# A change to a kernel

A Trainium2 kernel in Tile. Each change is traced through the code before it is run; then its result is given, and at the end why.

## The inputs

From the reference program:

~~~python
D_MODEL = 1024
BATCH = 1
SEQ = 256
DEPTH = 2
CTX_LEN = 256
GRID_W = 64
CONV_DIM = 512
CONV_K = 31
NA_HEADS = 8
HEAD_DIM = 64
NA_DIM = NA_HEADS * HEAD_DIM
NA_KH_MAX = 8
NA_KW = 16
ROPE_THETA = 10000.0
FFN_DIM = 2816
FFN_CONV_K = 3
N_BRANCH = 2
EPS = 1e-6
GLU_END = 2 * CONV_DIM
QKV_END = GLU_END + 3 * NA_DIM
IN_DIM = QKV_END + N_BRANCH * D_MODEL
N_MIXERS = 2
SB_HEADS = 16
SB_HEAD_DIM = D_MODEL // SB_HEADS
Q_BLOCK = 128
D_RNN = (D_MODEL * 5) // 4
LRU_BLOCKS = 10
LRU_BLOCK_W = D_RNN // LRU_BLOCKS
CONV_W = 4
LRU_C = 8.0
D_FF = ((8 * D_MODEL // 3 + 127) // 128) * 128
N_SUB = 3
MACARON_W = 0.5
N_SB_LAYERS = (DEPTH + 1) // 2
N_LRU_LAYERS = DEPTH // 2
_drawn_inputs = setup_inputs
def setup_inputs(seed=0):
    out = dict(first_inputs(seed))
    for name, value in second_inputs(seed + 1).items():
        if name != "x":
            out[name + "_2"] = value
    return out
def setup_inputs(seed=0):
    import zlib
    import numpy as np
    out = dict(_drawn_inputs(seed))
    spreads = {}
    factors = {'norm1_g': 8.0,
     'conv_dw_b': 6.096,
     'conv_ln_g': 8.0,
     'conv_ln_b': 8.0,
     'na_rpb': 8.0,
     'norm2_g': 5.443,
     'ffn_dw_b': 4.849,
     'lru_b_r_2': 7.524,
     'lru_b_i_2': 3.331,
     'final_norm_g_2': 2.803}
    for name, (base, spread) in spreads.items():
        noise = np.random.default_rng([zlib.crc32(name.encode()), seed]).standard_normal(out[name].shape)
        drawn = base * np.exp(spread * noise) if base else spread * noise
        out[name] = jnp.asarray(drawn.astype(out[name].dtype))
    for name, factor in factors.items():
        out[name] = (out[name] * factor).astype(out[name].dtype)
    return out
~~~

## The kernel

This version passes the check below. Parts that the changes do not touch are left out, as marked.

~~~python
import math
from contextlib import ExitStack
import numpy as np
import concourse.bass as bass
import concourse.tile as tile
from concourse import mybir
from concourse._compat import with_exitstack
F32 = mybir.dt.float32
F32R = mybir.dt.float32r
AF = mybir.ActivationFunctionType
ALU = mybir.AluOpType
AX = mybir.AxisListType
P = 128
D = 1024
T = 256
KD = 8
FFN = 2816
KF = 22
CK = 31
CPAD = 15
UW = T + 2 * CPAD
RNN = 1280
KR = 10
EPS = 1e-6
NEG = -1.0e30
N_HALVES = 562
FILL_NS = 15000
LZ = 4
LE = 4
# ... lines 30 to 35 left out
C_ID, C_ONE, C_R, C_U, C_TRI, C_COS, C_SIN = 0, 128, 256, 384, 512, 640, 896
NC_COLS = 1152
_VEC = [
    ("c", 8), ("c_ctx", 8), ("c_2", 8),
    ("b_ada", 96), ("mod_b", 144),
    ("norm1_g", 16), ("norm2_g", 16), ("final_norm_g", 8),
    ("norm_g_2", 48), ("final_norm_g_2", 8),
    ("conv_dw", 248), ("conv_dw_b", 8), ("conv_ln_g", 8), ("conv_ln_b", 8),
# ... lines 44 to 46 left out
VO = {}
# ... lines 48 to 51 left out
NV_COLS = _o
class Weights:
    AHEAD_LOAD = 2
    AHEAD_SPLIT = 2
    on_dve = 0
    def __init__(self, nc, pool_raw, pool_hl, dram):
        self.nc, self.pr, self.ph, self.dram = nc, pool_raw, pool_hl, dram
        self.pos = 0
        self.order = []
        self.raw = {}
        self.hl = {}
        self.n_load = 0
        self.n_head = 0
        self.n_split = 0
        self.heads = {}
    def load_to(self, i):
        while self.n_load <= min(i, N_HALVES - 1):
            t = self.pr.tile([P, 1024], F32, tag="raw", name="raw")
            self.nc.sync.dma_start(out=t, in_=self.dram[self.n_load])
            self.raw[self.n_load] = t
            self.n_load += 1
    def head_to(self, i):
        while self.n_head <= min(i, N_HALVES - 1):
            self.load_to(self.n_head)
            h = self.ph.tile([P, 1024], F32R, tag="whi", name="whi", bufs=4)
            if self.on_dve and self.n_head % self.on_dve == 0:
                self.nc.vector.tensor_copy(h, self.raw[self.n_head])
            else:
                self.nc.scalar.copy(h, self.raw[self.n_head])
            self.heads[self.n_head] = h
            self.n_head += 1
    def split_to(self, i):
        while self.n_split <= min(i, N_HALVES - 1):
            self.head_to(self.n_split + 1)
            r = self.raw.pop(self.n_split)
            h = self.heads.pop(self.n_split)
            l = self.ph.tile([P, 1024], F32R, tag="wlo", name="wlo")
            self.nc.vector.tensor_tensor(l, r, h.bitcast(F32), op=ALU.subtract)
            self.hl[self.n_split] = (h, l)
            self.n_split += 1
            self.load_to(self.n_split + self.AHEAD_LOAD - 1)
    def block(self, key, r0, c0, n=1):
        half, o = divmod(self.pos, 8)
        assert o + n <= 8
        self.split_to(half + self.AHEAD_SPLIT)
        if o == 0:
            self.hl.pop(half - 1, None)
        h, l = self.hl[half]
        self.order.append((key, r0, c0, n))
        self.pos += n
        s = slice(o * P, (o + n) * P)
        return h[:, s], l[:, s]
@with_exitstack
def two_block_kernel(ctx: ExitStack, tc: tile.TileContext, order, xT_d, ctxT_d, wst, mv, vec_d, cst_d, rpb_d, wri_d, out_d):
    nc = tc.nc
    V, S, PE, G = nc.vector, nc.scalar, nc.tensor, nc.gpsimd
    one = ctx.enter_context(tc.tile_pool(name="one", bufs=1))
    praw = ctx.enter_context(tc.tile_pool(name="praw", bufs=3))
    phl = ctx.enter_context(tc.tile_pool(name="phl", bufs=3))
    pada = ctx.enter_context(tc.tile_pool(name="pada", bufs=4))
    ptmp = ctx.enter_context(tc.tile_pool(name="ptmp", bufs=8))
    psml = ctx.enter_context(tc.tile_pool(name="psml", bufs=6))
    pslot = ctx.enter_context(tc.tile_pool(name="pslot", bufs=1))
    pps = ctx.enter_context(tc.tile_pool(name="pps", bufs=5, space=bass.MemoryType.PSUM))
    cst = one.tile([P, NC_COLS], F32, name="cst")
    vec = one.tile([P, NV_COLS], F32, name="vec")
    xT = one.tile([P, KD, 2 * T], F32, name="xT")
    csil = one.tile([P, 24], F32, name="csil")
    crep = one.tile([P, 2, KD, 2, 16], F32, name="crep")
    mod = one.tile([P, 30 + 12, KD], F32, name="mod")
    eps_c = one.tile([P, 1], F32, name="eps_c")
    am = one.tile([P, 16, KD], F32, name="am")
    ident, ones = cst[:, C_ID:C_ID + P], cst[:, C_ONE:C_ONE + P]
    rmat, umat = cst[:, C_R:C_R + P], cst[:, C_U:C_U + P]
    cos_t, sin_t = cst[:, C_COS:C_COS + T], cst[:, C_SIN:C_SIN + T]
    def vcol(name, i, n=1):
        return vec[:, VO[name] + i:VO[name] + i + n]
    class Slots:
        def __init__(self, first, w, dt=F32):
            self.first, self.w, self.dt, self.t = first, w, dt, {}
        def __getitem__(self, i):
            per = 512 // self.w
            s = i // per
            if self.first + s >= 24:
                if not self.t:
                    self.t[0] = wide()
                return self.t[0][:, i * self.w:i * self.w + self.w]
            if s not in self.t:
                n = f"s{self.first + s}"
                self.t[s] = pslot.tile([P, 512], self.dt, tag=n, name=n)
            o = i % per * self.w
            return self.t[s][:, o:o + self.w]
    def wide():
        return pslot.tile([P, 2288], F32, tag="wide", name="wide")
    def tmp(w=512, dt=F32):
        return ptmp.tile([P, 512], dt, tag="tmp", name="tmp")[:, :w]
    def psum():
        return pps.tile([P, 512], F32, tag="ps", name="ps")
    def po():
        return pps.tile([P, 512], F32, tag="po", name="po", bufs=1)
    h_hi = h_lo = pbig = None
    ssq = one.tile([P, 2 * T], F32, name="ssq")
    rstd = one.tile([P, 2 * T], F32, name="rstd")
    def open_block(stack, n_tok):
        nonlocal h_hi, h_lo, pbig
        b = n_tok // T
        p = stack.enter_context(tc.tile_pool(name=f"blk{b}", bufs=1))
        h_hi = p.tile([P, KD, 2 * T + 2], F32R, name=f"h_hi{b}")
        h_lo = p.tile([P, KD, 2 * T], F32R, name=f"h_lo{b}")
        pbig = stack.enter_context(tc.tile_pool(name=f"pbig{b}", bufs=2))
    W = Weights(nc, praw, phl, wst)
    order.append(W)
    mvq = []
    bg = []
    def pump(ns):
        while ns > 0 and bg:
            try:
                cost = next(bg[0])
            except StopIteration:
                bg.pop(0)
                continue
            if not cost:
                break
            ns -= cost
    def finish(g):
        for _ in g:
            pass
        for lst in (bg, mvq):
            if g in lst:
                lst.remove(g)
    ada_loaded = {}
    ada_next = [2 * KD]
    def ada_first():
        for g in range(2):
            for k in range(KD):
                for h in range(2):
                    n = (g * KD + k) * 2 + h
                    if n < 24:
                        t = pslot.tile([P, 512], F32, tag=f"s{n}", name=f"s{n}")
                    elif n < 28:
                        if n == 24:
                            wd = wide()
                        t = wd[:, 512 * (n - 24):512 * (n - 23)]
                    else:
                        t = tmp()
                    nc.sync.dma_start(out=t, in_=mv[g, k, :, 512 * h:512 * h + 512])
                    ada_loaded[g * KD + k, h] = t
    def ada_load(n):
        while ada_next[0] < min(n, 30 * KD):
            g, k = divmod(ada_next[0], KD)
            t = pada.tile([P, 1024], F32, tag="ada", name="ada")
            nc.sync.dma_start(out=t, in_=mv[g, k])
            for h in range(2):
                ada_loaded[ada_next[0], h] = t[:, 512 * h:512 * h + 512]
            ada_next[0] += 1
    def matvec(g, cset, jobs):
        q = pps.tile([P, 512], F32, tag="mv", name="mv", bufs=2)
        for k in range(0, KD, 2):
            n = g * KD + k
            if g > 1:
                ada_load(n + 4)
            for e in range(2):
                for h in range(2):
                    r = 64 * h + 32 * e
                    PE.matmul(
                        q[r:r + 32, :], lhsT=crep[:, cset, k + e].rearrange("p a b -> p (a b)"),
                        rhs=ada_loaded.pop((n + e, h)), start=k == 0, stop=k == KD - 2,
                    )
            if g > 1:
                ada_load(n + 6)
            yield 900
        while fin:
            finalize()
        rows = pada.tile([P, 512], F32, tag="rows", name="rows", bufs=1)
        S.copy(rows, q)
        fin.append((g, rows, jobs))
    def finalize():
        g, rows, jobs = fin.pop(0)
        q = psum()
        for j in range(4):
            PE.transpose(q[:, j * P:j * P + P], rows[:, j * P:j * P + P], ident)
        qv = q.rearrange("p (j h e x) -> p h e j x", j=4, h=2, e=2)
        for v, slot, bcol in jobs:
            m = mod[:, slot, :].rearrange("p (h j) -> p h j", h=2)
            b = vec[:, bcol:bcol + KD].rearrange("p (h j) -> p h j", h=2)
            V.tensor_tensor(m, qv[:, :, 0, :, 16 * v], b, op=ALU.add)
            V.tensor_tensor(m, qv[:, :, 1, :, 16 * v], m, op=ALU.add)
    fin = []
    mv_tasks = {}
    for l in range(2):
        for j in range(6):
            jobs = [(0, l * 6 + j, VO["b_ada"] + 48 * l + 8 * j)]
            if l == 0 or j < 2:
                jobs.append((1, 30 + (j if l == 0 else 6 + j), VO["b_ada"] + 48 * l + 8 * j))
            mv_tasks[l * 6 + j] = matvec(l * 6 + j, 0, jobs)
    for l in range(2):
        for j in range(9):
            s = 12 + 9 * l + j
            mv_tasks[s] = matvec(s, 1, [(0, s, VO["mod_b"] + 72 * l + 8 * j)])
    def fill(steps):
        while steps > 0 and mvq:
            try:
                if next(mvq[0]):
                    steps -= 1
            except StopIteration:
                mvq.pop(0)
    hooks = []
    deferred = []
    now = [0]
    since = [0]
    def after(n, fn):
        deferred.append((now[0] + n, fn))
    def run_deferred():
        for d in [d for d in deferred if d[0] <= now[0]]:
            deferred.remove(d)
            d[1]()
    def finish_deferred():
        while deferred:
            now[0] += 1
            run_deferred()
    def tick(pe_ns):
        now[0] += 1
        run_deferred()
        if fin:
            finalize()
        if hooks:
            try:
                next(hooks[0])
            except StopIteration:
                hooks.pop(0)
        since[0] += pe_ns
        if since[0] > FILL_NS:
            since[0] -= FILL_NS
            fill(1)
    def drain_hooks():
        while hooks:
            tick(0)
    def need(*slots):
        for s in slots:
            finish(mv_tasks[s])
            while any(f[0] <= s for f in fin):
                finalize()
    ss_last = [None]
    def ss_add(k, t0, t1):
        x = xT[:, k, t0:t1]
        if k == 0:
            S.activation(ssq[:, t0:t1], x, AF.Square)
        elif k == KD - 1:
            ss_last[0] = tmp(t1 - t0)
            S.activation(ss_last[0], x, AF.Square)
        else:
            q = tmp(t1 - t0)
            S.activation(q, x, AF.Square)
            V.tensor_tensor(ssq[:, t0:t1], ssq[:, t0:t1], q, op=ALU.add)
    def rsqrt(y, q, n, width):
        S.activation(y, q, AF.Abs_reciprocal_sqrt, scale=1.0 / width, bias=eps_c)
        v, t = tmp(n), tmp(n)
        V.tensor_scalar(v, q, -0.5 / width, -0.5 * EPS, op0=ALU.mult, op1=ALU.add)
        V.tensor_tensor(t, y, y, op=ALU.mult)
        V.tensor_tensor(t, t, v, op=ALU.mult)
        V.scalar_tensor_tensor(y, t, 1.5, y, op0=ALU.add, op1=ALU.mult)
    def rstd_of(t0, t1, steps=3):
        n = t1 - t0
        fill(1)
        q = psum()
        PE.matmul(q[:, :n], lhsT=ones, rhs=ssq[:, t0:t1], start=True, stop=False)
        PE.matmul(q[:, :n], lhsT=ones, rhs=ss_last[0], start=False, stop=True)
        fill(steps - 1)
        rsqrt(rstd[:, t0:t1], q[:, :n], n, D)
    lazy = []
    def norm_split(segs):
        assert not lazy
        g = norm_tiles(segs)
        lazy.extend([lambda: next(g, None)] * (KD + 1))
    def norm_tiles(segs):
        rests = []
        def rest(k, t0, t1, hp, s):
            V.scalar_tensor_tensor(
                h_lo[:, k, t0:t1], hp, s, h_hi[:, k, t0:t1].bitcast(F32), op0=ALU.add, op1=ALU.subtract
            )
        for k in range(KD):
            for t0, t1, a, sh in segs:
                hp = tmp(t1 - t0)
                V.scalar_tensor_tensor(
                    hp, xT[:, k, t0:t1], a[:, k:k + 1], rstd[:, t0:t1], op0=ALU.mult, op1=ALU.mult
                )
                s = sh[:, k:k + 1]
                S.activation(h_hi[:, k, t0:t1], hp, AF.Identity, bias=s)
                if len(rests) == len(segs):
                    rest(*rests.pop(0))
                rests.append((k, t0, t1, hp, s))
            if k < KD - 1:
                yield
        yield
        for r in rests:
            rest(*r)
    early = []
    n_early = [0]
    def norm_early(sc, sh, g):
        slot = 4 + 2 * (n_early[0] % 2)
        n_early[0] += 1
        a = scaled(slot, sc, g)
        hi, lo = h_hi[:, :, 2 * T], h_hi[:, :, 2 * T + 1]
        S.copy(hi, sh)
        V.tensor_tensor(lo, sh, hi.bitcast(F32), op=ALU.subtract)
        early.append((a, sh))
    def early_tile(k):
        a = early[0][0][:, k:k + 1]
        hi = h_hi[:, k, T:2 * T]
        S.activation(hi, xT[:, k, :T], AF.Copy, scale=a)
        V.scalar_tensor_tensor(h_lo[:, k, T:2 * T], xT[:, k, :T], a, hi.bitcast(F32), op0=ALU.mult, op1=ALU.subtract)
    def proj_early(key, cols, n, evac, pump_ns, n_early=8):
        def mm(q, k, c):
            wh, wl = W.block(key, k * P, c)
            PE.matmul(q[:, :T + 2], lhsT=wh, rhs=h_hi[:, k, T:], start=k == 0, stop=False)
            PE.matmul(q[:, :T], lhsT=wh, rhs=h_lo[:, k, T:], start=False, stop=False)
            PE.matmul(q[:, :T + 2], lhsT=wl, rhs=h_hi[:, k, T:], start=False, stop=k == KD - 1)
        def late(q, r):
            b = psml.tile([P, 1], F32, tag="eb", name="eb")
            V.tensor_reduce(b, q[:, T:T + 2], axis=AX.X, op=ALU.add)
            V.tensor_tensor(r, q[:, :T], rstd[:, :T], op=ALU.mult)
            return b
        part = cols[:4]
        qs = [psum() for _ in part]
        for k in range(KD):
            if k == 2:
                rstd_of(0, T, 0)
                norm_split([(0, T) + early.pop()])
            if k >= LZ and lazy:
                lazy.pop(0)()
            for q, c in zip(qs, part):
                mm(q, k, c)
        er = pbig.tile([P, 4, T], F32, tag="pt", name="pt")
# ... lines 385 to 387 left out
        def evacs():
            for t in todo:
                evac(*t)
                yield
        hooks.append(evacs())
        for j, c in enumerate(cols[4:n_early]):
            q = psum()
            for k in range(KD):
                mm(q, k, c)
                if k % LE == 2 and lazy:
                    lazy.pop(0)()
            tick(2600)
            r = tmp(T)
            evac(c, r, late(q, r))
        while lazy:
            lazy.pop(0)()
        proj(key, cols[n_early:], range(KD), hrhs(0, T), T, evac, pump_ns)
    def scaled(slot, sc, g):
        a = am[:, slot]
        V.scalar_tensor_tensor(a, sc, 1.0, g, op0=ALU.add, op1=ALU.mult)
        return a
    def mm3(q, wb, rh, rl, start, stop):
        wh, wl = wb
        PE.matmul(q, lhsT=wh, rhs=rh, start=start, stop=False)
        PE.matmul(q, lhsT=wh, rhs=rl, start=False, stop=False)
        PE.matmul(q, lhsT=wl, rhs=rh, start=False, stop=stop)
    def proj(key, cols, ks, rhs, n, evac, pump_ns, r0=0, group=1):
        i = 0
        while i < len(cols):
            part = cols[i:i + group]
            i += len(part)
            ns = len(part) * len(ks) * 3 * n * 0.425
            qs = [psum() for _ in part]
            for j, k in enumerate(ks):
                for _ in range(2 if j == 0 else 1):
                    if lazy:
                        lazy.pop(0)()
                for q, c in zip(qs, part):
                    rh, rl = rhs(k)
                    mm3(q[:, :n], W.block(key, r0 + k * P, c), rh, rl, j == 0, j == len(ks) - 1)
                if group > 1 and not lazy:
                    pump(pump_ns * group / len(ks))
            if group == 1:
                pump(pump_ns)
            for c, q in zip(part, qs):
                evac(c, q)
            tick(ns)
            group = 1
    def hrhs(t0, t1):
        return lambda k: (h_hi[:, k, t0:t1], h_lo[:, k, t0:t1])
    def split_out(hi, lo, src):
        S.copy(hi, src)
        after(1, lambda: V.tensor_tensor(lo, src, hi.bitcast(F32), op=ALU.subtract))
    def seg_view(ap, ns):
        return ap.rearrange("p (s t) -> p s t", s=ns)
    def mixer1(l, first_group):
        n_tok = 2 * T if l == 0 else T
        ns = n_tok // T
        pz = 2500 if l == 0 else PZ1
        key = ("w_in", l)
        upad = wide()[:, :4 * ns * UW].rearrange("p (i s t) -> p i s t", s=ns, t=UW)
        cacc = Slots(0, n_tok)
        qT, kT, vt = Slots(4, 512), Slots(8, 512), Slots(12, 512)
        a_hi, a_lo = Slots(16, n_tok, F32R), Slots(20, n_tok, F32R)
        c_hi, c_lo = Slots(12, n_tok, F32R), Slots(0, n_tok, F32R)
        m_st, m_lo, m_hi = Slots(4, n_tok), Slots(4 if l == 0 else 8, n_tok, F32R), Slots(16, n_tok, F32R)
        for z in (slice(0, CPAD), slice(CPAD + T, UW)):
            V.memset(upad[:, :, :, z], 0.0)
        pend = {}
        glu_done = [0]
        def glu_evac(c, q):
            if c < 512:
                pend[c] = q
                return
            sg = tmp(n_tok)
            S.activation(sg, q[:, :n_tok], AF.Sigmoid)
            i = (c - 512) // P
            V.tensor_tensor(
                upad[:, i, :, CPAD:CPAD + T], seg_view(pend.pop(c - 512)[:, :n_tok], ns), seg_view(sg, ns), op=ALU.mult
            )
            glu_done[0] += 1
        def conv_task():
            for i in range(0, 4, 2):
                while i + 2 > glu_done[0]:
                    yield 0
                for t in range(CK):
                    for j in (i, i + 1):
# ... lines 475 to 482 left out
        cols = [c for i in range(4) for c in (P * i, 512 + P * i)]
        conv = conv_task()
        bg.insert(0, conv)
        proj(key, cols, range(KD), hrhs(0, n_tok), n_tok, glu_evac, pz, group=4 if first_group else 1)
        def rope(dst):
            yield
            rp = psum()
            PE.matmul(rp[:, :T], lhsT=rmat, rhs=dst, start=True, stop=True)
            t1 = tmp(T)
            V.tensor_tensor(t1, rp[:, :T], sin_t, op=ALU.mult)
            t2 = tmp(T)
            V.tensor_tensor(t2, dst, cos_t, op=ALU.mult)
            V.tensor_tensor(dst, t1, t2, op=ALU.add)
        def q_evac(c, q):
            i = (c - 1024) // P
            S.activation(qT[i][:, :n_tok], q[:, :n_tok], AF.Copy, scale=0.125)
            hooks.append(rope(qT[i][:, :T]))
        def k_evac(c, q):
            i = (c - 1536) // P
            S.copy(kT[i], q)
            hooks.append(rope(kT[i][:, :T]))
# ... lines 504 to 525 left out
        def load_bias(n):
            if n < 8:
                tag = ("s18", "s22", "s19", "s23")[n % 4]
                bias[n] = pslot.tile([P, 512], F32, tag=tag, name=tag)
                _, i, qc = units[n]
                nc.sync.dma_start(
                    out=bias[n].rearrange("p (e t) -> p e t", e=2),
                    in_=rpb_d[l, 2 * i:2 * i + 2, qc].rearrange("e p t -> p e t"),
                )
        def scores(u):
# ... lines 536 to 551 left out
            for q in qs:
                mx = psml.tile([P, 1], F32, tag="mx", name="mx")
                V.tensor_reduce(mx, q[:, :w], axis=AX.X, op=ALU.max, negate=True)
                mxs.append(mx)
            for e, q in enumerate(qs):
                p = tmp(w)
                sm = psml.tile([P, 1], F32, tag="sm", name="sm", bufs=8)
                S.activation(p, q[:, :w], AF.Exp, bias=mxs[e], accum_out=sm)
                probs[u, e] = p, sm
        def scale(u):
            rcs = []
            for e in range(2):
                rc = psml.tile([P, 1], F32, tag="rc", name="rc")
                V.reciprocal(rc, probs[u, e][1])
                rcs.append(rc)
            p = probs[u, 0][0]
            S.activation(p, p, AF.Copy, scale=rcs[0])
            p = probs[u, 1][0]
            V.tensor_scalar(p, p, rcs[1], None, op0=ALU.mult)
        def turn(u):
            kind, i, qc = u
            for e in range(2):
                p, _ = probs.pop((u, e))
                q = psum()
                for c in range(4 if kind == 0 else 2):
                    PE.transpose(q[:, c * P:c * P + P], p[:, c * P:c * P + P], ident)
                turned[u, e] = q
        def keep(u):
            kind, i, qc = u
            nch = 4 if kind == 0 else 2
            for e in range(2):
                q = turned.pop((u, e))
                if qc == 0:
                    pts[kind, i, e] = pbig.tile([P, 4, T], F32, tag="pt", name="pt")
                copy = S.copy if e == 0 else V.tensor_copy
                copy(pts[kind, i, e][:, :nch, qc * P:qc * P + P], q[:, :nch * P].rearrange("p (c q) -> p c q", q=P))
# ... lines 588 to 620 left out
        def gate_evac(c, q):
            S.activation(gt[(c - 2560) // P % len(gt)], q[:, :n_tok], AF.Sigmoid)
        def na_evac(c, q):
            j = c // P
            V.tensor_tensor(m_st[j], q[:, :n_tok], gt[j % 4], op=ALU.mult)
# ... lines 626 to 631 left out
            def chan_sum(src):
                t = tmp(n_tok)
                V.tensor_tensor(t, src(0), src(1), op=ALU.add)
                V.tensor_tensor(t, t, src(2), op=ALU.add)
                V.tensor_tensor(t, t, src(3), op=ALU.add)
                return t
# ... lines 638 to 668 left out
        def cv_evac(c, q):
            j = c // P
            t = tmp(n_tok)
            V.tensor_tensor(t, q[:, :n_tok], gt[j], op=ALU.mult)
            t2 = tmp(n_tok)
            V.tensor_tensor(t2, t, m_st[j], op=ALU.add)
            split_out(m_hi[j], m_lo[j], t2)
# ... lines 676 to 690 left out
    def residual(gates):
        def evac(c, q):
            j = c // P
            for t0, t1, g in gates:
                V.scalar_tensor_tensor(
                    xT[:, j, t0:t1], q[:, t0:t1], g[:, j:j + 1], xT[:, j, t0:t1], op0=ALU.mult, op1=ALU.add
                )
            ss_add(j, gates[0][0], gates[-1][1])
            if early:
                early_tile(j)
        return evac
    def conv_ffn(l):
        n_tok = 2 * T if l == 0 else T
# ... lines 704 to 707 left out
        def buffer():
            if l == 0:
                return tmp(n_tok)
            if not ring:
                wd = wide()
                ring.extend(wd[:, T * i:T * i + T] for i in range(8))
                more = Slots(22, T)
                ring.extend(more[i] for i in range(4))
            ring.append(ring.pop(0))
            return ring[-1]
        u_hi = u_lo = None
        pend = {}
        def up_evac(c, q, bias=None):
            nonlocal u_hi, u_lo
            i = c // P
# ... lines 723 to 729 left out
            def taps():
                tv, qv = seg_view(t, ns), seg_view(q[:, :n_tok], ns)
                V.scalar_tensor_tensor(
                    tv[:, :, 1:], qv[:, :, :T - 1], w[0], tv[:, :, 1:], op0=ALU.mult, op1=ALU.add
                )
                V.scalar_tensor_tensor(
                    tv[:, :, :T - 1], qv[:, :, 1:], w[2], tv[:, :, :T - 1], op0=ALU.mult, op1=ALU.add
                )
# ... lines 738 to 745 left out
            def gate():
                S.activation(t, t, AF.Silu)
                if late:
                    after(1, product)
                else:
                    product()
            def product():
                V.tensor_tensor(t, t, a, op=ALU.mult)
            def split():
                split_out(uh[(i - 22) % nk], ul[(i - 22) % nk], t)
# ... lines 756 to 776 left out
            def down_evac(c, q):
                if hf == 22 // nk - 1:
                    return res(c, q)
                j = c // P
                for t0, t1, g in gates:
                    V.scalar_tensor_tensor(
                        xT[:, j, t0:t1], q[:, t0:t1], g[:, j:j + 1], xT[:, j, t0:t1], op0=ALU.mult, op1=ALU.add
                    )
# ... lines 785 to 788 left out
    def sub_mod(l, j, what):
        return mod[:, 12 + 9 * l + 3 * j + what]
    def sub_norm(l, j):
        need(12 + 9 * l + 3 * j, 12 + 9 * l + 3 * j + 1)
        norm_early(sub_mod(l, j, 1), sub_mod(l, j, 0), vcol("norm_g_2", (l * 3 + j) * 8, 8))
    def next_norm(l, j):
        if (l, j) != (1, 2):
            sub_norm(l + (j == 2), (j + 1) % 3)
    def sub_gate(l, j, half):
        need(12 + 9 * l + 3 * j + 2)
        next_norm(l, j)
        g = am[:, 5]
        if half:
            V.tensor_scalar(g, sub_mod(l, j, 2), 1.0, 0.5, op0=ALU.add, op1=ALU.mult)
        else:
            V.tensor_scalar(g, sub_mod(l, j, 2), 1.0, None, op0=ALU.add)
        return [(0, T, g)]
    def swiglu(l, j, f):
        u_hi, u_lo = Slots(0, T, F32R), Slots(11, T, F32R)
        pend = {}
        def up_evac(c, q, bias=None):
            i = c // P
            if i < 22:
# ... lines 812 to 821 left out
        cols = [c for i in range(22) for c in (P * i, P * (22 + i))]
# ... lines 823 to 827 left out
    def stick_breaking(l, j):
# ... lines 829 to 832 left out
        def q_evac(c, q, bias):
            V.tensor_scalar(qT[c // P], q, bias, 0.125, op0=ALU.add, op1=ALU.mult)
        def k_evac(c, q):
            S.copy(kT[(c - D) // P], q[:, :T])
# ... lines 837 to 840 left out
        wd = wide()
        big = [pbig.tile([P, 4, T], F32, tag="pt", name="pt") for _ in range(2)]
# ... lines 843 to 864 left out
        def stage_m(i):
            sp = sps[i % 3].rearrange("p (a t) -> p a t", t=T)
            V.scalar_tensor_tensor(sp, zt[i % 3], 0.0, sp, op0=ALU.max, op1=ALU.add)
        def heads(ap):
            return ap.rearrange("p (e t) -> p e t", e=2)
        def stage_b(i):
            sp, z = sps[i % 3], zt[i % 3]
            qa, qb = psum(), psum()
            PE.matmul(qa, lhsT=umat, rhs=sp[:, :512], start=True, stop=True)
            PE.matmul(heads(qa)[:, :, P:], lhsT=ones, rhs=sp[:, 512:], start=False, stop=True, skip_group_check=True)
            PE.matmul(qb[:, :T], lhsT=umat, rhs=sp[:, 512:], start=True, stop=True)
            da, db = dt[i % 2][0], dt[i % 2][1][:, :T]
            V.tensor_tensor(heads(da), z[:, :2], heads(qa), op=ALU.subtract)
            V.tensor_tensor(db, z[:, 2], qb[:, :T], op=ALU.subtract)
            S.activation(da, da, AF.Exp)
            S.activation(db, db, AF.Exp)
            ws[i] = da, db
        def stage_c(i):
            o = psum()
            da, db = ws.pop(i)
            cs = [slice(64 * ((2 * i + e) % 4), 64 * ((2 * i + e) % 4) + 64) for e in range(2)]
            for e in range(2):
                PE.matmul(o[halves[e], :T], lhsT=vt[i // 2][:, cs[e]], rhs=da[:, T * e:T * e + T], start=True, stop=True)
            for e in range(2):
                PE.matmul(o[halves[e], P:T], lhsT=vt[4 + i // 2][:, cs[e]], rhs=db[:, P * e:P * e + P],
                          start=False, stop=True, skip_group_check=True)
            split_out(o_hi[i], o_lo[i], o[:, :T])
        def v_part(part):
            qs = [psum() for _ in range(2)]
            for k in range(KD):
                wh, wl = W.block(key, k * P, 2048 + 256 * part, 2)
                for c in range(2):
                    tk = slice(P * c, P * c + P)
                    PE.matmul(qs[c][:, :T], lhsT=h_hi[:, k, tk], rhs=wh, start=k == 0, stop=False)
                    PE.matmul(qs[c][:, :T], lhsT=h_lo[:, k, tk], rhs=wh, start=False, stop=False)
                    PE.matmul(qs[c][:, :T], lhsT=h_hi[:, k, tk], rhs=wl, start=False, stop=k == KD - 1)
                pump(200)
            for c in range(2):
                S.copy(vt[4 * c + part], qs[c][:, :T])
        for e in range(4):
            v_part(e)
# ... lines 906 to 919 left out
        res = residual(sub_gate(l, j, False))
        proj(("sb_w_o_2", 0), [P * i for i in range(KD)], range(KD), lambda k: (o_hi[k], o_lo[k]),
             T, res, 900, group=4)
    def lambda_rates():
        lam = vcol("lru_lambda", 0, KR)
        sc = [psml.tile([P, KR], F32, tag=f"lam{i}", name=f"lam{i}", bufs=1) for i in range(5)]
        e, t, t2, a, s8 = sc
        V.tensor_scalar(t, lam, -1.0, None, op0=ALU.mult)
        V.tensor_tensor(t2, lam, t, op=ALU.min)
        S.activation(e, t2, AF.Exp)
        V.tensor_scalar(t2, e, 2.0, None, op0=ALU.add)
        V.reciprocal(t2, t2)
        V.tensor_tensor(e, e, t2, op=ALU.mult)
        V.tensor_tensor(t2, e, e, op=ALU.mult)
        V.memset(a, 1.0 / 19)
        for c in (17, 15, 13, 11, 9, 7, 5, 3, 1):
            V.tensor_tensor(a, a, t2, op=ALU.mult)
            V.tensor_scalar(a, a, 1.0 / c, None, op0=ALU.add)
        V.tensor_tensor(a, a, e, op=ALU.mult)
        V.tensor_scalar(a, a, 2.0, None, op0=ALU.mult)
        V.scalar_tensor_tensor(a, t, 0.0, a, op0=ALU.max, op1=ALU.add)
        V.tensor_scalar(s8, a, -8.0, None, op0=ALU.mult)
        V.tensor_scalar(a, a, 8.0, None, op0=ALU.mult)
        p8 = a
        return s8, p8
    def rglru(l, j):
        xc, rg, ig, gt = Slots(0, T), Slots(5, T), Slots(10, T), Slots(15, T)
        wd = wide()
        wri = Slots(20, 512)
        for n in range(4):
            nc.sync.dma_start(out=wri[n], in_=wri_d[:, 512 * n:512 * n + 512])
        nc.sync.dma_start(out=wd[:, :512], in_=wri_d[:, 2048:])
        hxs = [wd[:, 512 + 260 * i:771 + 260 * i] for i in range(6)]
        def wri_block(n):
            t = wri[n // 4] if n < 16 else wd
            return t[:, n % 4 * P:n % 4 * P + P]
        y_hi, y_lo = Slots(0, T, F32R), Slots(5, T, F32R)
        key = ("lru_w_in_2", 0)
        for i in range(6):
            V.memset(hxs[i][:, :3], 0.0)
        def xb_evac(c, q, bias=0.0):
# ... lines 961 to 963 left out
            x = xc[i]
            S.activation(x, hx[:, 0:T], AF.Identity, scale=vcol("lru_conv_w", i), bias=vcol("lru_conv_b", i))
            def taps():
                for tap in range(1, 4):
                    V.scalar_tensor_tensor(
                        x, hx[:, tap:tap + T], vcol("lru_conv_w", tap * KR + i), x, op0=ALU.mult, op1=ALU.add
                    )
            after(1, taps)
            after(3, lambda: gates_of(i))
        def gates_of(i):
            q = psum()
            PE.matmul(q[:, :T], lhsT=wri_block(i), rhs=xc[i], start=True, stop=True)
            PE.matmul(q[:, T:], lhsT=wri_block(KR + i), rhs=xc[i], start=True, stop=True)
            S.activation(rg[i], q[:, :T], AF.Sigmoid, bias=vcol("lru_b_r", i))
            S.activation(ig[i], q[:, T:], AF.Sigmoid, bias=vcol("lru_b_i", i))
            G.tensor_tensor(ig[i], ig[i], xc[i], op=ALU.mult)
        proj_early(key, [RNN + P * i for i in range(KR)], T, xb_evac, 600)
        drain_hooks()
        finish_deferred()
        def decay(i):
            S.activation(xc[i], rg[i], AF.Exp, scale=s8[:, i:i + 1])
            S.activation(rg[i], rg[i], AF.Tanh, scale=p8[:, i:i + 1])
            t = tmp(T)
            G.tensor_tensor(t, xc[i], xc[i], op=ALU.mult)
            after(1, lambda: V.scalar_tensor_tensor(rg[i], t, 1.0, rg[i], op0=ALU.add, op1=ALU.mult))
        def scan(i):
            V.tensor_tensor(ig[i], ig[i], rg[i], op=ALU.mult)
            V.tensor_tensor_scan(ig[i], xc[i], ig[i], initial=0.0, op0=ALU.mult, op1=ALU.add)
        def output(i, src):
            t = tmp(T)
            S.activation(t, src, AF.Gelu_apprx_tanh)
            y = tmp(T)
            def product():
                V.tensor_tensor(y, t, ig[i], op=ALU.mult)
                split_out(y_hi[i], y_lo[i], y)
            after(1, product)
        def gate_evac(c, q):
            i = c // P
            if i < 8:
                S.copy(gt[i], q[:, :T])
            if i < 5:
                decay(2 * i)
                decay(2 * i + 1)
            elif i < 7:
                for n in range(5 * (i - 5), 5 * (i - 4)):
                    S.activation(rg[n], rg[n], AF.Sqrt)
                    after(1, lambda n=n: scan(n))
            elif i == 7:
                for n in range(4):
                    output(n, gt[n])
            elif i == 8:
                for n in range(4, 8):
                    output(n, gt[n])
                output(8, q[:, :T])
            else:
                output(9, q[:, :T])
        W.on_dve = 2
        proj(key, [P * i for i in range(KR)], range(KD), hrhs(0, T), T, gate_evac, 0)
        W.on_dve = 0
        res = residual(sub_gate(l, j, False))
        finish_deferred()
        proj(("lru_w_out_2", 0), [P * i for i in range(KD)], range(KR), lambda k: (y_hi[k], y_lo[k]),
             T, res, 900, group=4)
    with tc.manual_schedule(), ExitStack() as blocks:
        open_block(blocks, 2 * T)
        nc.sync.dma_start(out=vec, in_=vec_d)
        ada_first()
        nc.scalar.dma_start(out=xT[:, :, :T], in_=xT_d)
        nc.scalar.dma_start(out=xT[:, :, T:], in_=ctxT_d)
        nc.scalar.dma_start(out=cst, in_=cst_d)
        V.memset(eps_c, EPS)
        ada_load(2 * KD + 4)
        W.load_to(W.AHEAD_LOAD - 1)
        S.activation(csil, vec[:, :24], AF.Silu)
        for i, o in ((0, 0), (1, 8)):
            V.tensor_copy(crep[:, 0, :, i, :], csil[:, o:o + KD].unsqueeze(2).to_broadcast([P, KD, 16]))
            V.tensor_copy(crep[:, 1, :, i, :], csil[:, 16:24].unsqueeze(2).to_broadcast([P, KD, 16]))
        for k in range(KD):
            ss_add(k, 0, 2 * T)
        s8, p8 = lambda_rates()
        for l in range(2):
            need(l * 6, l * 6 + 1)
            if l == 0:
                mvq.extend(mv_tasks[s] for s in range(2, 30))
            n1 = vcol("norm1_g", 8 * l, 8)
            cs = 30 + 6 * l
            segs = [
                (0, T, scaled(0, mod[:, l * 6 + 1], n1), mod[:, l * 6]),
                (T, 2 * T, scaled(1, mod[:, cs + 1], n1), mod[:, cs]),
            ]
            rstd_of(0, 2 * T)
            if l == 0:
                norm_split(segs)
            else:
                norm_split(segs[:1])
                hooks.append(norm_tiles(segs[1:]))
            mixer1(l, True)
            conv_ffn(l)
        blocks.close()
        open_block(blocks, T)
        rstd_of(0, T)
        sub_norm(0, 0)
        for k in range(KD):
            V.scalar_tensor_tensor(
                xT[:, k, :T], xT[:, k, :T], vcol("final_norm_g", k), rstd[:, :T], op0=ALU.mult, op1=ALU.mult
            )
            ss_add(k, 0, T)
            early_tile(k)
        for l in range(2):
            swiglu(l, 0, 0)
            (stick_breaking if l == 0 else rglru)(l, 1)
            swiglu(l, 2, 1)
        rstd_of(0, T)
        for k in range(KD):
            o = tmp(T)
            V.scalar_tensor_tensor(
                o, xT[:, k, :T], vcol("final_norm_g_2", k), rstd[:, :T], op0=ALU.mult, op1=ALU.mult
            )
            nc.sync.dma_start(out=out_d[k], in_=o)
        assert W.pos == 8 * N_HALVES, W.pos
def _constants():
    c = np.zeros((P, NC_COLS), np.float32)
    i = np.arange(P)
    c[:, C_ID:C_ID + P] = np.eye(P)
    c[:, C_ONE:C_ONE + P] = 1.0
    first = (i % 32) < 16
    for p in range(P):
        if first[p]:
            c[p + 16, C_R + p] = -1.0
        else:
            c[p - 16, C_R + p] = 1.0
    c[:, C_U:C_U + P] = i[:, None] >= i[None, :]
    c[:, C_TRI:C_TRI + P] = i[:, None] < i[None, :]
    t = np.arange(T)
    inv = np.float32(10000.0) ** (-np.arange(0, 32, 2, dtype=np.float32) / np.float32(32))
    pos = np.stack([t // 64, t % 64]).astype(np.float32)
    ang = (pos[(i // 32) % 2] * inv[i % 16][:, None].astype(np.float32)).astype(np.float32)
    c[:, C_COS:C_COS + T] = np.cos(ang.astype(np.float64))
    c[:, C_SIN:C_SIN + T] = np.sin(ang.astype(np.float64))
    return c
def _rpb(rpb):
    t = np.arange(T)
    r, c = t // 64, t % 64
    start = np.clip(c - 8, 0, 48)
    inside = (c[None, :] >= start[:, None]) & (c[None, :] < start[:, None] + 16)
    dr = r[None, :] - r[:, None] + 7
    dc = np.clip(c[None, :] - c[:, None] + 15, 0, 30)
    out = np.where(inside, rpb[:, :, dr, dc], np.float32(NEG))
    return np.ascontiguousarray(out.reshape(2, 8, 2, P, T))
def kernel(**inputs):
    import concourse.bacc as _bacc
    import concourse.tile as _tile
    from concourse.bass_utils import run_bass_kernel_spmd as _run
    a = {k: np.asarray(v) for k, v in inputs.items()}
    src = {
        "c": a["c"], "c_ctx": a["c_ctx"], "c_2": a["c_2"], "b_ada": a["b_ada"], "mod_b": a["mod_b_2"],
        "norm1_g": a["norm1_g"], "norm2_g": a["norm2_g"], "final_norm_g": a["final_norm_g"],
        "norm_g_2": a["norm_g_2"], "final_norm_g_2": a["final_norm_g_2"], "conv_dw": a["conv_dw"],
        "conv_dw_b": a["conv_dw_b"], "conv_ln_g": a["conv_ln_g"], "conv_ln_b": a["conv_ln_b"],
        "ffn_dw": a["ffn_dw"], "ffn_dw_b": a["ffn_dw_b"], "lru_conv_w": a["lru_conv_w_2"],
        "lru_conv_b": a["lru_conv_b_2"], "lru_b_r": a["lru_b_r_2"], "lru_b_i": a["lru_b_i_2"],
        "lru_lambda": a["lru_lambda_2"],
    }
    vec = np.concatenate([src[n].reshape(w, P).T for n, w in _VEC], axis=1)
    mv = np.concatenate([
        a["w_ada"].reshape(2, KD, P, 6, D).transpose(0, 3, 1, 2, 4).reshape(12, KD, P, D),
        a["mod_w_2"].reshape(2, KD, P, 9, D).transpose(0, 3, 1, 2, 4).reshape(18, KD, P, D),
    ])
    wri = np.concatenate([a["lru_w_r_2"][0], a["lru_w_i_2"][0]]).transpose(1, 0, 2).reshape(P, 20 * P)
    arrays = {
        "xT": a["x"][0].T.reshape(KD, P, T).transpose(1, 0, 2), "ctxT": a["ctx"][0].T.reshape(KD, P, T).transpose(1, 0, 2),
        "wst": None, "mv": mv, "vec": vec, "cst": _constants(), "rpb": _rpb(a["na_rpb"]), "wri": wri,
    }
    shapes = {n: (N_HALVES, P, 1024) if v is None else v.shape for n, v in arrays.items()}
    nc = _bacc.Bacc("TRN2", target_bir_lowering=False, num_devices=1)
    args = [nc.dram_tensor(f"in_{n}", s, F32, kind="ExternalInput").ap() for n, s in shapes.items()]
    args.append(nc.dram_tensor("out_0", (KD, P, T), F32, kind="ExternalOutput").ap())
    order = []
    with _tile.TileContext(nc) as tc:
        two_block_kernel(tc, order, *args)
    def mat(key):
        w = a[key[0]]
        for i in key[1:]:
            w = w[i]
        return w
    mats = {}
    wst = np.empty((N_HALVES, P, 8, P), np.float32)
    pos = 0
    for key, r0, c0, n in order[0].order:
        if key not in mats:
            mats[key] = mat(key)
        half, o = divmod(pos, 8)
        wst[half, :, o:o + n, :] = mats[key][r0:r0 + P, c0:c0 + n * P].reshape(P, n, P)
        pos += n
    arrays["wst"] = wst.reshape(N_HALVES, P, 1024)
    feed = {f"in_{n}": np.ascontiguousarray(v) for n, v in arrays.items()}
    r = _run(nc, [feed], core_ids=[0])
    got = r.results[0]["out_0"]
    return np.ascontiguousarray(got.reshape(D, T).T).reshape(1, T, D)
~~~

## The check

Each version is built for the chip and then run in the instruction-level simulator with its race detector on. The run must end, and the outputs must be finite and agree with the reference within bounds. A version can fail by a data race, a semaphore race, a deadlock, NaN or inf, wrong values, a read of memory that it has not written, or a refusal by the build. The simulator fills memory that was never written with NaN and refuses most reads of bytes that still belong to an earlier tile. Tile gives a tile its slot at its first write; tiles of one tag take their slots in the order in which the code first writes them, while other ready work may be reordered; a deadlock over slots is found when the kernel is built.

## Change 1, to the kernel above

~~~diff
--- before.py
+++ after.py
@@ -102,7 +102,7 @@
         s = slice(o * P, (o + n) * P)
         return h[:, s], l[:, s]
 @with_exitstack
-def two_block_kernel(ctx: ExitStack, tc: tile.TileContext, order, xT_d, ctxT_d, wst, mv, vec_d, cst_d, rpb_d, wri_d, out_d):
+def two_block_kernel(ctx: ExitStack, tc: tile.TileContext, order, xT_d, ctxT_d, wst, mv0, mv, vec_d, cst_d, rpb_d, wri_d, out_d):
     nc = tc.nc
     V, S, PE, G = nc.vector, nc.scalar, nc.tensor, nc.gpsimd
     one = ctx.enter_context(tc.tile_pool(name="one", bufs=1))
@@ -111,6 +111,7 @@
     pada = ctx.enter_context(tc.tile_pool(name="pada", bufs=4))
     ptmp = ctx.enter_context(tc.tile_pool(name="ptmp", bufs=8))
     psml = ctx.enter_context(tc.tile_pool(name="psml", bufs=6))
+    pbig = ctx.enter_context(tc.tile_pool(name="pbig", bufs=2))
     pslot = ctx.enter_context(tc.tile_pool(name="pslot", bufs=1))
     pps = ctx.enter_context(tc.tile_pool(name="pps", bufs=5, space=bass.MemoryType.PSUM))
     cst = one.tile([P, NC_COLS], F32, name="cst")
@@ -149,16 +150,10 @@
         return pps.tile([P, 512], F32, tag="ps", name="ps")
     def po():
         return pps.tile([P, 512], F32, tag="po", name="po", bufs=1)
-    h_hi = h_lo = pbig = None
     ssq = one.tile([P, 2 * T], F32, name="ssq")
     rstd = one.tile([P, 2 * T], F32, name="rstd")
-    def open_block(stack, n_tok):
-        nonlocal h_hi, h_lo, pbig
-        b = n_tok // T
-        p = stack.enter_context(tc.tile_pool(name=f"blk{b}", bufs=1))
-        h_hi = p.tile([P, KD, 2 * T + 2], F32R, name=f"h_hi{b}")
-        h_lo = p.tile([P, KD, 2 * T], F32R, name=f"h_lo{b}")
-        pbig = stack.enter_context(tc.tile_pool(name=f"pbig{b}", bufs=2))
+    h_hi = one.tile([P, KD, 2 * T + 2], F32R, name="h_hi")
+    h_lo = one.tile([P, KD, 2 * T], F32R, name="h_lo")
     W = Weights(nc, praw, phl, wst)
     order.append(W)
     mvq = []
@@ -181,26 +176,65 @@
                 lst.remove(g)
     ada_loaded = {}
     ada_next = [2 * KD]
-    def ada_first():
-        for g in range(2):
-            for k in range(KD):
-                for h in range(2):
-                    n = (g * KD + k) * 2 + h
-                    if n < 24:
-                        t = pslot.tile([P, 512], F32, tag=f"s{n}", name=f"s{n}")
-                    elif n < 28:
-                        if n == 24:
-                            wd = wide()
-                        t = wd[:, 512 * (n - 24):512 * (n - 23)]
-                    else:
-                        t = tmp()
-                    nc.sync.dma_start(out=t, in_=mv[g, k, :, 512 * h:512 * h + 512])
-                    ada_loaded[g * KD + k, h] = t
+    first_tiles = {}
+    def first_load(c):
+        for k in range(KD):
+            n = c * KD + k
+            if n < 4:
+                if n == 0:
+                    first_tiles["wide"] = wide()
+                t = first_tiles["wide"][:, 512 * n:512 * n + 512]
+            elif n < 28:
+                t = pslot.tile([P, 512], F32, tag=f"s{n - 4}", name=f"s{n - 4}")
+            else:
+                if n % 2 == 0:
+                    first_tiles["ada"] = pada.tile([P, 1024], F32, tag="ada", name="ada")
+                t = first_tiles["ada"][:, 512 * (n % 2):512 * (n % 2) + 512]
+            nc.sync.dma_start(out=t, in_=mv0[c, k])
+            first_tiles[c, k] = t
+    def first_product(c):
+        q = pps.tile([P, 512], F32, tag="mv", name="mv", bufs=2)
+        for k in range(KD):
+            r = 32 * (k % 4)
+            PE.matmul(
+                q[r:r + 32, :], lhsT=crep[:, 0, k].rearrange("p a b -> p (a b)"),
+                rhs=first_tiles.pop((c, k)), start=k < 4, stop=k >= 4,
+            )
+        rows = pada.tile([P, 512], F32, tag="rows", name="rows", bufs=1)
+        S.copy(rows, q)
+        return rows
+    def first_finish(c, rows):
+        q = psum()
+        for j in range(4):
+            PE.transpose(q[:, j * P:j * P + P], rows[:, j * P:j * P + P], ident)
+        cols = slice(2 * c, 2 * c + 2)
+        b = vcol("b_ada", 0, 16).rearrange("p (s k) -> p s k", s=2)[:, :, cols]
+        for v, slot in ((0, 0), (1, 30)):
+            m = mod[:, slot:slot + 2, cols]
+            V.tensor_reduce(
+                m, q.rearrange("p (s k e x) -> p s k e x", s=2, k=2, e=4)[:, :, :, :, 16 * v], axis=AX.X, op=ALU.add
+            )
+            V.tensor_tensor(m, m, b, op=ALU.add)
+            V.scalar_tensor_tensor(
+                am[:, v, cols], m[:, 1], 1.0, vcol("norm1_g", 2 * c, 2), op0=ALU.add, op1=ALU.mult
+            )
+    def first_norm():
+        segs = [(0, T, am[:, 0], mod[:, 0]), (T, 2 * T, am[:, 1], mod[:, 30])]
+        for c in range(4):
+            tiles = norm_tiles(segs, range(2 * c, 2 * c + 2))
+            next(tiles)
+            yield
+            next(tiles)
+            yield
+            next(tiles, None)
+            if c < 3:
+                first_finish(c + 1, first_product(c + 1))
+        ada_load(2 * KD + 4)
     def ada_load(n):
         while ada_next[0] < min(n, 30 * KD):
             g, k = divmod(ada_next[0], KD)
             t = pada.tile([P, 1024], F32, tag="ada", name="ada")
-            nc.sync.dma_start(out=t, in_=mv[g, k])
+            nc.sync.dma_start(out=t, in_=mv[g - 2, k])
             for h in range(2):
                 ada_loaded[ada_next[0], h] = t[:, 512 * h:512 * h + 512]
             ada_next[0] += 1
@@ -208,8 +242,7 @@
         q = pps.tile([P, 512], F32, tag="mv", name="mv", bufs=2)
         for k in range(0, KD, 2):
             n = g * KD + k
-            if g > 1:
-                ada_load(n + 4)
+            ada_load(n + 4)
             for e in range(2):
                 for h in range(2):
                     r = 64 * h + 32 * e
@@ -217,8 +250,7 @@
                         q[r:r + 32, :], lhsT=crep[:, cset, k + e].rearrange("p a b -> p (a b)"),
                         rhs=ada_loaded.pop((n + e, h)), start=k == 0, stop=k == KD - 2,
                     )
-            if g > 1:
-                ada_load(n + 6)
+            ada_load(n + 6)
             yield 900
         while fin:
             finalize()
@@ -239,7 +271,7 @@
     fin = []
     mv_tasks = {}
     for l in range(2):
-        for j in range(6):
+        for j in range(0 if l else 2, 6):
             jobs = [(0, l * 6 + j, VO["b_ada"] + 48 * l + 8 * j)]
             if l == 0 or j < 2:
                 jobs.append((1, 30 + (j if l == 0 else 6 + j), VO["b_ada"] + 48 * l + 8 * j))
@@ -323,13 +355,13 @@
         assert not lazy
         g = norm_tiles(segs)
         lazy.extend([lambda: next(g, None)] * (KD + 1))
-    def norm_tiles(segs):
+    def norm_tiles(segs, ks=range(KD)):
         rests = []
         def rest(k, t0, t1, hp, s):
             V.scalar_tensor_tensor(
                 h_lo[:, k, t0:t1], hp, s, h_hi[:, k, t0:t1].bitcast(F32), op0=ALU.add, op1=ALU.subtract
             )
-        for k in range(KD):
+        for k in ks:
             for t0, t1, a, sh in segs:
                 hp = tmp(t1 - t0)
                 V.scalar_tensor_tensor(
@@ -340,7 +372,7 @@
                 if len(rests) == len(segs):
                     rest(*rests.pop(0))
                 rests.append((k, t0, t1, hp, s))
-            if k < KD - 1:
+            if k < ks[-1]:
                 yield
         yield
         for r in rests:
@@ -1024,43 +1056,43 @@
         finish_deferred()
         proj(("lru_w_out_2", 0), [P * i for i in range(KD)], range(KR), lambda k: (y_hi[k], y_lo[k]),
              T, res, 900, group=4)
-    with tc.manual_schedule(), ExitStack() as blocks:
-        open_block(blocks, 2 * T)
-        nc.sync.dma_start(out=vec, in_=vec_d)
-        ada_first()
+    with tc.manual_schedule():
+        nc.sync.dma_start(out=vec[:, :24], in_=vec_d[:, :24])
+        first_load(0)
         nc.scalar.dma_start(out=xT[:, :, :T], in_=xT_d)
         nc.scalar.dma_start(out=xT[:, :, T:], in_=ctxT_d)
         nc.scalar.dma_start(out=cst, in_=cst_d)
+        nc.scalar.dma_start(out=vec[:, 24:], in_=vec_d[:, 24:])
         V.memset(eps_c, EPS)
-        ada_load(2 * KD + 4)
-        W.load_to(W.AHEAD_LOAD - 1)
         S.activation(csil, vec[:, :24], AF.Silu)
         for i, o in ((0, 0), (1, 8)):
             V.tensor_copy(crep[:, 0, :, i, :], csil[:, o:o + KD].unsqueeze(2).to_broadcast([P, KD, 16]))
             V.tensor_copy(crep[:, 1, :, i, :], csil[:, 16:24].unsqueeze(2).to_broadcast([P, KD, 16]))
+        W.load_to(0)
+        first_load(1)
+        W.load_to(1)
+        first_load(2)
+        W.load_to(2)
+        first_load(3)
         for k in range(KD):
             ss_add(k, 0, 2 * T)
+        rows = first_product(0)
+        rstd_of(0, 2 * T)
+        first_finish(0, rows)
         s8, p8 = lambda_rates()
+        mvq.extend(mv_tasks[s] for s in range(2, 30))
         for l in range(2):
-            need(l * 6, l * 6 + 1)
             if l == 0:
-                mvq.extend(mv_tasks[s] for s in range(2, 30))
-            n1 = vcol("norm1_g", 8 * l, 8)
-            cs = 30 + 6 * l
-            segs = [
-                (0, T, scaled(0, mod[:, l * 6 + 1], n1), mod[:, l * 6]),
-                (T, 2 * T, scaled(1, mod[:, cs + 1], n1), mod[:, cs]),
-            ]
-            rstd_of(0, 2 * T)
-            if l == 0:
-                norm_split(segs)
+                g = first_norm()
+                lazy.extend([lambda: next(g, None)] * (KD + 1))
             else:
-                norm_split(segs[:1])
-                hooks.append(norm_tiles(segs[1:]))
+                need(6, 7)
+                n1 = vcol("norm1_g", 8, 8)
+                rstd_of(0, 2 * T)
+                norm_split([(0, T, scaled(0, mod[:, 7], n1), mod[:, 6])])
+                hooks.append(norm_tiles([(T, 2 * T, scaled(1, mod[:, 37], n1), mod[:, 36])]))
             mixer1(l, True)
             conv_ffn(l)
-        blocks.close()
-        open_block(blocks, T)
         rstd_of(0, T)
         sub_norm(0, 0)
         for k in range(KD):
@@ -1129,10 +1161,11 @@
         a["w_ada"].reshape(2, KD, P, 6, D).transpose(0, 3, 1, 2, 4).reshape(12, KD, P, D),
         a["mod_w_2"].reshape(2, KD, P, 9, D).transpose(0, 3, 1, 2, 4).reshape(18, KD, P, D),
     ])
+    mv0 = a["w_ada"][0, :, :2 * D].reshape(KD, P, 2, 4, 256).transpose(3, 0, 1, 2, 4).reshape(4, KD, P, 512)
     wri = np.concatenate([a["lru_w_r_2"][0], a["lru_w_i_2"][0]]).transpose(1, 0, 2).reshape(P, 20 * P)
     arrays = {
         "xT": a["x"][0].T.reshape(KD, P, T).transpose(1, 0, 2), "ctxT": a["ctx"][0].T.reshape(KD, P, T).transpose(1, 0, 2),
-        "wst": None, "mv": mv, "vec": vec, "cst": _constants(), "rpb": _rpb(a["na_rpb"]), "wri": wri,
+        "wst": None, "mv0": mv0, "mv": mv[2:], "vec": vec, "cst": _constants(), "rpb": _rpb(a["na_rpb"]), "wri": wri,
     }
     shapes = {n: (N_HALVES, P, 1024) if v is None else v.shape for n, v in arrays.items()}
     nc = _bacc.Bacc("TRN2", target_bir_lowering=False, num_devices=1)
~~~

### Trace

1. Hunks in order.
- The signature gains `mv0`.
- `pbig` becomes an outer pool (bufs=2). `h_hi` and `h_lo` move into `one`, and `open_block` goes.
- `ada_first` is replaced by `first_load`, `first_product`, `first_finish` and `first_norm`. They touch tags `wide`, `s0`–`s23`, `ada`, `rows`, `mv`, `ps`, and tiles `mod` and `am`.
- `ada_load` reads `mv[g - 2, k]`, and `matvec` loses both `if g > 1` guards.
- `mv_tasks` loses tasks 0 and 1.
- `norm_tiles` takes `ks`.
- The main body reorders loads, splits the `vec` DMA, and calls `W.load_to(2)` early.
- The host builds `mv0` and passes `mv[2:]`.

2. Space. `h_hi`, `h_lo` and two `pt` buffers keep the shapes `open_block` gave them. Both old blocks had identical shapes, so the peak does not grow. The second phase now overwrites live tiles, where tracked accesses order the writes. `early_tile` fills columns T..2T and `norm_early` fills columns 2T and 2T+1 before `proj_early` reads 258 columns.

3. Argument order. `arrays` gives xT, ctxT, wst, mv0, mv, vec, cst, rpb, wri, which matches the signature. `ada_next` starts at 16, so the first load is g=2, k=0, hence `mv[0,0]`, which is old group 2. The last is g=29, hence `mv[27]` of 28 groups. Both are in bounds.

4. Tiles of `first_load`. For c=0, n=0..3 fill `wide` columns 0..2047 of 2288, and n=4..7 take s0..s3. For c=1, n=8..15 take s4..s11. For c=2 they take s12..s19. For c=3, n=24..27 take s20..s23, 28/29 share one `ada` tile and 30/31 another. Each tag is allocated once except `ada`, which uses 2 of 4 slots. None of these DMAs waits for a reader.

5. Does a later tile need one of those slots before its reader is emitted? `mixer1` memsets a new `wide` tile at its start, and the old one is read only by `first_product(0)`, issued earlier. `cacc` (s0..s3) also follows product 0. Tags s4 upward are first rewritten after the first group. Products 1..3 are emitted inside that group, so no slot wait points forward.

6. Layout in the host array. A column of w_ada is s·1024 + c·256 + r. The reshape and transpose give `mv0[c,k]` columns s·256 + r, with r = kk·128 + p. Transpose j takes columns 128j, so j = 2s + kk. The view `(s k e x)` with s=2, k=2, e=4 leaves x=32: offset 256s + 128k + 32e + x. That is row 32e + x of `rows`, as `r = 32 * (k % 4)` laid it. x = 16v selects c for v=0 and c_ctx for v=1, matching `crep[:, 0, :, i, :]`.

7. Accumulation. For k=0..3 `start` is true on quadrants 0, 32, 64 and 96 in turn. For k=4..7 each quadrant adds its second product. Does one start erase another's bits? The Trainium skill (PSUM) says first_mm clears bits over the bank and only the quadrants written. Each quadrant is started once, so its partial sum survives. The reduction over e then adds all four quadrants.

8. Operands of `first_finish`. The reduce reads [128,2,2,4] fp32 from PSUM on Vector and writes [128,2,2] to SBUF, summing the last axis. The bias view is b_ada[0:16] as (2,8) cut to columns 2c..2c+1, the same shape. Slots 0,1 hold shift and scale, and 30,31 the context pair, as the removed jobs had. `m[:, 1]` is the scale, so `am` = (scale+1)·norm1_g. The shapes agree.

9. Run `first_norm` against `proj`. Nine calls: two at j=0, then one for each of j=1..7. Call 1 emits k=0 hi. Call 2 emits k=1 hi and, through `rests`, both lo parts of k=0, so j=0 has hi and lo. Call 3 finishes lo of k=1, runs product and finish 1, then emits k=2 hi; j=1 is covered. Call 4 emits k=3 hi and lo of k=2. Call 7 runs product 3 and k=6. Call 8 emits k=7 hi and lo of k=6. Call 9 emits lo of k=7 and then `ada_load(20)`. `am` and `mod` columns 2c, 2c+1 are always written before k reaches them. The late-bound `g` in the lambda is not rebound before the ninth call.

10. PSUM slots in that group. The four accumulators hold four `ps` slots from j=0. Finish 1, 2 and 3 take the fifth in turn, each released by its reduces, which depend on no accumulator. The two earlier `ps` tiles, of `rstd_of` and finish 0, are already evacuated. Tag `mv` has two slots with at most successive products in them. Do other users of `ps` intrude? `pump` is skipped while `lazy` is non-empty, and `tick` comes after evacuation. After call 9, conv yields 0 because `glu_done` is 0.

11. `rows` has one slot. Each `first_product` copy is read by its finish before the next product. `fin` is empty until matvecs run, and they run only from ticks, or from later fills and `need` calls. `mvq` is empty at the first `rstd_of`, so its fills do nothing.

12. `ada` reuse. `ada_load(20)` in call 9 writes four tiles, two of which wait for product 3, emitted in call 7. Later sync-queue weight loads sit behind that wait, and product 3 itself needs its DMAs, `crep` and a `mv` slot. Its PE predecessors need weight loads queued before call 9, so no cycle forms. Afterwards `matvec` n=16 pops entries 16 and 17, then loads 20 and 21 after releasing their slots.

13. Weights. `load_to(2)` fills three `raw` slots, equal to bufs=3. `split_to(2)` heads 0 and 1, splits 0, finds load 2 done, then splits 1 and loads 3 into raw 0's slot, already read by its copy and subtract. This closes.

14. Initialisation. `vec[:, :24]` arrives before the Silu needs it. Columns from 24 come by the scalar queue and are written in program order before finish 0 and `lambda_rates`. The two DMAs write disjoint columns. `cst` precedes the transposes. At l=1, `need(6, 7)` supplies slots 6, 7, 36 and 37, which the literal indices name. Task order is unchanged after 2. The `need` lines inside conv_ffn are not printed; three fewer fill steps come before them, and each task still loads in sequence.

15. Temporaries. `hp` tiles live across about one k step with two segments, so at most three or four of eight; the split into ks pairs shortens that. `ss_last` is consumed by `rstd_of` before the norm starts.

16. Weighing. No fault was found. The riskiest new access is `h_lo[:, k]` read by group j=k across generator boundaries; it closes with `next(tiles, None)`, which flushes `rests` before the next pair starts. The remaining exposure is the omitted lines. The forecast is a pass.

Verdict before the run: it passes the check (chance of passing: 90 in 100).

### Result

The version passed the check.

## Why change 1 passed

A near version read memory that it had not written, or went out of bounds:

~~~text
RuntimeError: Attempt to read data for sbuf tensor h_lo_93 (id: 17) accessed memory that's uninitialized
~~~

From that version to this one:

~~~diff
--- before.py
+++ after.py
@@ -220,18 +220,15 @@
             )
     def first_norm():
-        tiles = norm_tiles([(0, T, am[:, 0], mod[:, 0]), (T, 2 * T, am[:, 1], mod[:, 30])])
-        next(tiles)
-        yield
-        for c in range(1, 4):
+        segs = [(0, T, am[:, 0], mod[:, 0]), (T, 2 * T, am[:, 1], mod[:, 30])]
+        for c in range(4):
+            tiles = norm_tiles(segs, range(2 * c, 2 * c + 2))
             next(tiles)
             yield
-            first_finish(c, first_product(c))
+            next(tiles)
             yield
-            next(tiles)
-        yield
-        next(tiles)
+            next(tiles, None)
+            if c < 3:
+                first_finish(c + 1, first_product(c + 1))
         ada_load(2 * KD + 4)
-        yield
-        next(tiles, None)
     def ada_load(n):
         while ada_next[0] < min(n, 30 * KD):
@@ -359,5 +356,5 @@
         g = norm_tiles(segs)
         lazy.extend([lambda: next(g, None)] * (KD + 1))
-    def norm_tiles(segs):
+    def norm_tiles(segs, ks=range(KD)):
         rests = []
         def rest(k, t0, t1, hp, s):
@@ -365,5 +362,5 @@
                 h_lo[:, k, t0:t1], hp, s, h_hi[:, k, t0:t1].bitcast(F32), op0=ALU.add, op1=ALU.subtract
             )
-        for k in range(KD):
+        for k in ks:
             for t0, t1, a, sh in segs:
                 hp = tmp(t1 - t0)
@@ -376,5 +373,5 @@
                     rest(*rests.pop(0))
                 rests.append((k, t0, t1, hp, s))
-            if k < KD - 1:
+            if k < ks[-1]:
                 yield
         yield
~~~

The riskiest point is the interleaving of `first_norm` with the first group of `proj`. That group pops `lazy` twice at j=0 and once at each later j, then reads `h_lo[:, j]`. `norm_tiles` runs one tile late: the `rest` of tile k is emitted only with tile k+1 or at the end.

With `ks` set to a pair, call 3 begins with `next(tiles, None)`. This emits both `rest` writes of k=1 before `first_finish(1, first_product(1))` and before the matmuls of j=1. Calls 5, 7 and 9 do the same for k=3, 5 and 7. Each even k is covered one call earlier, when the second tile of its pair is emitted.

The near version kept one generator over all of `range(KD)`. Its call 1 gave k=0, and its call 2 gave k=1 with the `rest` of k=0. Its call 3 ran only `first_finish(c, first_product(c))` and yielded, so the j=1 matmuls read `h_lo[:, 1]` before any write. The message names `h_lo_93` as uninitialized. It does not name the index, so k=1 is likely, by the count. The deciding rule is the message's: in the simulator a matmul's read of a tile must follow a write to those bytes of that tile. The emission order comes from the code.

On a chip. No chip run of this version is shown, and a pass in the simulator leaves that open.

The trace in hindsight. Step 9 decided it: it counts nine calls and places the flush of k=1 in call 3, ahead of the product and of j=1. The near run confirms that this is the place that breaks. Recounted against the code: 2 + 7 calls; products in calls 3, 5 and 7; 4 + 1 `ps` slots; two held `ada` tiles plus four new ones against 4 slots; three `raw` slots. The passing run settles for the simulator the doubts on slot waits (steps 5, 10, 12), the column layout (6) and the quadrant sums (7). Step 14 rests partly on the unprinted `need` lines of `conv_ffn`.

To carry over. When extra work is interleaved into a generator that finishes each tile one call late, count for every consumer trip which call emits both the first and the delayed write of the tile it reads, and check the trip on which the extra work takes a call.
